# A change to a kernel

A Trainium2 kernel in raw Bass. Each change is traced through the code before it is run; then its result is given, and at the end why.

## The inputs

From the reference program:

~~~python
D_MODEL = 2048
BATCH = 1
SEQ = 256
DEPTH = 1
D_MIX = D_MODEL
D_POOL = D_MIX // 2
POOL_WINDOWS = (2, 4, 8, 16)
N_POOL_GROUPS = len(POOL_WINDOWS)
POOL_GROUP_DIM = D_POOL // N_POOL_GROUPS
D_GLA = D_MIX - D_POOL
GLA_HEADS = 4
GLA_DV = D_GLA // GLA_HEADS
GLA_DK_TOTAL = D_GLA // 2
GLA_DK = GLA_DK_TOTAL // GLA_HEADS
GLA_GATE_RANK = 16
GATE_LOGIT_NORMALIZER = 16.0
CHUNK = 64
D_IN = D_POOL + 2 * GLA_DK_TOTAL + 2 * D_GLA + GLA_GATE_RANK
D_FF = 5632
EPS = 1e-6
DEPTH_2 = 2
HEAD_DIM = 128
N_HEADS_A = D_MODEL // HEAD_DIM
N_KV_A = 4
ROT_DIM = HEAD_DIM // 4
IDX_HEADS = 16
IDX_DIM = 64
IDX_ROT = IDX_DIM // 4
TOPK_MAX = 256
N_HEADS_B = D_MODEL // HEAD_DIM
N_KV_B = 4
BLOCK_Q = 128
PLE_DIM = 256
ROPE_THETA = 500000.0
LN_EPS = 1e-5
N_A_LAYERS = DEPTH_2 // 2
N_B_LAYERS = DEPTH_2 - N_A_LAYERS
ALPHA = (2.0 * DEPTH_2) ** 0.25
BETA = (8.0 * DEPTH_2) ** -0.25
WIDTH_A = N_HEADS_A * HEAD_DIM
KVW_A = N_KV_A * HEAD_DIM
WIDTH_B = N_HEADS_B * HEAD_DIM
def setup_inputs(seed=0):
    out = dict(first_inputs(seed))
    for name, value in second_inputs(seed + 1).items():
        if name != "x":
            out[name + "_2"] = value
    return out
def setup_inputs(seed=0):
    import zlib
    import numpy as np
    out = dict(_drawn_inputs(seed))
    spreads = {}
    factors = {'ffn1_norm': 6.188,
     'mix_norm': 3.862,
     'b_alpha': 8.0,
     'gla_norm': 8.0,
     'ffn2_norm': 8.0,
     'final_norm': 3.204}
    for name, (base, spread) in spreads.items():
        noise = np.random.default_rng([zlib.crc32(name.encode()), seed]).standard_normal(out[name].shape)
        drawn = base * np.exp(spread * noise) if base else spread * noise
        out[name] = __import__('jax').numpy.asarray(drawn.astype(out[name].dtype))
    for name, factor in factors.items():
        out[name] = (out[name] * factor).astype(out[name].dtype)
    return out
~~~

## The kernel

This version passes the check below. Parts that the changes do not touch are left out, as marked.

~~~python
from contextlib import ExitStack
import numpy as np
import concourse.bass as bass
from concourse import mybir
F32 = mybir.dt.float32
F32R = mybir.dt.float32r
I32 = mybir.dt.int32
ALU = mybir.AluOpType
ACT = mybir.ActivationFunctionType
AX = mybir.AxisListType
P = 128
SEQ = 256
TT = SEQ // P
# ... lines 14 to 16 left out
NB = 512
HB = NB // 2
CH = 8
# ... lines 20 to 25 left out
HEADS, KVH, HD = 16, 4, 128
IH, ID = 16, 64
NSEL = 64
ROT, IROT = 16, 8
# ... lines 30 to 37 left out
def shape_constants():
# ... lines 39 to 52 left out
    consts = np.concatenate([np.asarray(m, np.float32) for m in mats] + [rows], axis=1)
# ... lines 54 to 56 left out
    return np.ascontiguousarray(consts, np.float32), np.ascontiguousarray(band, np.float32)
class Stage:
    def __init__(self, name, kind, n, tiles, pair, weights, width=NB):
# ... lines 60 to 62 left out
        self.before = {}
        self.ahead = []
# ... lines 65 to 72 left out
class Batch:
    def __init__(self, source, pair, kt, gain=None):
        self.source, self.pair, self.kt, self.gain = source, pair, kt, gain
        self.number = None
def paired_rounds(eng, stage, body):
    first = min(stage.n, 2) if stage.n > 4 else stage.n
    for k in range(first):
        body(k, k)
    if stage.n > first:
        with eng.Fori(0, (stage.n - first) // 2) as i:
            for u in range(2):
                body(i * 2 + (first + u), u)
def build(nc, A, out, upto=None):
    ctx = ExitStack()
    with ctx:
        def sb(name, shape, dt=F32):
            return ctx.enter_context(nc.sbuf_tensor(name, shape, dt))
        def overlaid(*groups):
            made = {}
            longest = max(groups, key=lambda g: sum(int(np.prod(s[1:])) for _, s, _ in g))
            for g in groups:
                if g is longest:
# ... lines 95 to 102 left out
        def sem(name):
            if name not in sems:
                sems[name] = ctx.enter_context(nc.semaphore(name))
            return sems[name]
        raw = sb("raw", [P, CH, 2, NB])
# ... lines 108 to 135 left out
        con = sb("con", [P, 7 * P + ROT + IROT])
        vrow = sb("vrow", [P, P])
        vec = sb("vec", [P, P])
        posi = sb("posi", [P, TT], I32)
        trig = sb("trig", [P, 6, TT, ROT + IROT])
# ... lines 141 to 143 left out
        def const(name):
            return con[:, CONST[name] * P:(CONST[name] + 1) * P]
# ... lines 146 to 155 left out
        def ffn(tag, w_in, w_out, xs, hs):
            w3 = w_in.rearrange("k (s f) -> k s f", s=2)
            got, f0 = [], 0
            for g, n in enumerate((8, 8, 6)):
# ... lines 160 to 163 left out
        W = A
        stages = ffn("ffn1", W["ffn1_w_in"], W["ffn1_w_out"], "P", "Q")
        M, A1, B1 = W["w_in_mix"], W["w_in_a_2"], W["w_in_b_2"]
        stages += [Stage("mix_pool", "project", 2, KT, "P", (M, 0, 0)),
# ... lines 168 to 172 left out
        stages += ffn("ffn2", W["ffn2_w_in"], W["ffn2_w_out"], "Q", "P")
        stages += [Stage("a_index", "project", 2, KT, "Q", (A1, 0, 5120)),
                   Stage("a_tail", "project", 1, KT, "Q", (A1, 0, 6144), 80),
                   Stage("a_kv", "project", 2, KT, "Q", (A1, 0, 2048)),
                   Stage("a_q", "project", 4, KT, "Q", (A1, 0, 0)),
# ... lines 178 to 187 left out
        if upto is not None:
            stages = stages[:[s.name for s in stages].index(upto) + 1]
        by_name = {s.name: s for s in stages}
        r = a = 0
        for s in stages:
            s.r0, s.a0 = r, a
            r, a = r + s.n, a + (4 if s.kind == "ple" else s.n)
        last = stages[-1]
        GAIN = dict(ffn1=0, mix=16, ffn2=32, final=48, pool=64, gla=72)
        def columns(buf, kt0=0):
            return lambda kt: [buf[:, t, (kt - kt0 + j) * P:(kt - kt0 + j + 1) * P] for j in range(2) for t in range(TT)]
        follows = {"ffn1_out2": ("P", "mix"), "mix_out": ("Q", "ffn2"), "ffn2_out2": ("Q", "final"), "gate0": ("P", None)}
        for n, s in enumerate(stages):
            nxt = stages[n + 1] if n + 1 < len(stages) else None
            if n == 0:
                s.ahead = [Batch(columns(h), "P", kt, GAIN["ffn1"]) for kt in range(0, KT, 2)]
            if s.name == "mix_out":
                s.before.setdefault(0, []).extend(Batch(columns(tm, 8), "P", kt, "gla") for kt in range(8, KT, 2))
# ... lines 206 to 212 left out
            if s.kind == "gate":
                made = [Batch(columns(h), s.pair, kt) for kt in range(0, KT, 2)]
                s.ahead, s.early = made[0:4], made[4:6]
# ... lines 216 to 226 left out
        for s in stages:
            for b in s.ahead:
                b.number, latest[b.pair, b.kt], n = n, n, n + 1
            for k in range(s.n):
                for c in range(CH):
                    if c == 2 and k == 0:
                        for b in s.early:
                            b.number, latest[b.pair, b.kt], n = n, n, n + 1
                    if c == 4:
                        for b in s.before.get(k, []):
                            b.number, latest[b.pair, b.kt], n = n, n, n + 1
# ... lines 238 to 243 left out
        def batches_of(s, k, peeled):
            got = list(s.before.get(k, [])) if peeled else []
            if s.kind == "ffn_in" and not (peeled and k == 0):
                got.append(("hid", k))
            return got
        def resolve(s, b, u):
            if isinstance(b, Batch):
                return b.number, b.number % 2, b.pair, b.kt, b.gain
# ... lines 252 to 262 left out
        plan("vec", 0)
# ... lines 264 to 270 left out
        if "a_kv" in by_name:
            for n, name in enumerate(("ik", "iq00", "iq01", "iq10", "iq11")):
# ... lines 273 to 277 left out
            for g in range(KVH):
                for name, m in (("qa0", 0), ("qa1", 1), ("l0", 2), ("l10", 3), ("l11", 0), ("pt0", 1), ("pt10", 2), ("pt11", 3),
# ... lines 280 to 309 left out
        def wait_freed(eng, name):
            b, n = uses[name]
            eng.wait_ge(freed_s[b], n + 1)
        landed = [sem(f"weights_landed_{c}") for c in range(CH)]
        hi_done, lo_done, chunk_used = sem("weights_hi_done"), sem("weights_lo_done"), sem("chunk_used")
# ... lines 315 to 322 stand in the diff
        def sums_done(eng, s, k):
            eng.wait_ge(chunk_used, (s.r0 + k) * CH + (CH + USED0))
        def attention_done(eng, stage):
            for t in range(TT):
                wait_freed(eng, f"{'oa' if stage == 'a_out' else 'ob'}{t}_{KVH - 1}")
        def angles(dve, link):
            posf = small[:, 72:74]
            dve.wait_ge(sem("pos_in"), 16)
            dve.wait_ge(const_in, 16)
            link(dve.tensor_copy(posf, posi[:, :]))
            ang, turns, left = (trig[:, i, :, :] for i in range(3))
            for t in range(TT):
                ins = dve.tensor_scalar(trig[:, 0, t, :], con[:, 7 * P:7 * P + ROT + IROT], posf[:, t:t + 1], None, ALU.mult)
            link(ins)
            link(dve.tensor_scalar(turns, ang, 1.0 / (2.0 * np.pi), MAGIC, ALU.mult, ALU.add))
            link(dve.tensor_scalar(turns, turns, MAGIC, None, ALU.subtract))
            link(dve.scalar_tensor_tensor(left, turns, -TWO_PI[0], ang, ALU.mult, ALU.add))
            for part in TWO_PI[1:]:
                link(dve.scalar_tensor_tensor(left, turns, -part, left, ALU.mult, ALU.add))
            dve.tensor_scalar(left, left, PI, -PI, ALU.min, ALU.max).then_inc(sem("trig_args"), 1)
        UQ, UK, UV = 1024, 1536, 2048
        def cols(t, first, n=P):
            return aq["u"][:, t, first:first + n]
        def gla_pe(pe, stage, k, c):
# ... lines 347 to 363 left out
            def chunk_states(n):
                t, half = n // 2, n % 2
                rows = slice(half * CHUNK, (half + 1) * CHUNK)
# ... lines 367 to 373 left out
            def outputs(t):
                for j in range(2):
# ... lines 376 to 378 left out
                    for hd in (2 * j, 2 * j + 1):
                        o = slice((hd % 2) * GDV, (hd % 2 + 1) * GDV)
# ... lines 381 to 387 left out
                                                skip_group_check=True)
                    filled(ins, f"og{t}{j}")
            step = (stage, k, c)
# ... lines 391 to 396 stand in the diff
                pool_sums(c)
                pool_maps(c - 1)
            elif step == ("mix_qk", 0, 4):
# ... lines 400 to 404 left out
            elif step == ("mix_qk", 0, 5):
# ... lines 406 to 410 left out
            elif step == ("mix_qk", 1, 1):
# ... lines 412 to 418 left out
            elif step == ("mix_v", 0, 1):
                pe.wait_ge(acc_free, by_name["mix_qk"].a0 + 2 + FREE0)
                for t in range(TT):
                    for name, first in (("qT", UQ), ("kT", UK)):
                        b = use(f"{name}{t}")
                        for hd in range(GH):
                            ins = pe.transpose(b[:, hd * P:(hd + 1) * P], cols(t, first + hd * P), ident)
                        filled(ins, f"{name}{t}")
            elif step == ("mix_v", 0, 5):
# ... lines 428 to 434 left out
            elif step == ("mix_gate", 0, 1):
                pe.wait_ge(acc_free, by_name["mix_v"].a0 + 2 + FREE0)
                chunk_states(0)
            elif step == ("mix_gate", 0, 2):
# ... lines 439 to 441 left out
            elif step == ("mix_gate", 0, 4):
                chunk_states(2)
            elif step == ("mix_gate", 0, 6):
                outputs(0)
            elif step == ("mix_gate", 0, 7):
                outputs(1)
        def gla_act(act, stage, k, c):
            pooled, ex, soft = ab["pooled"], ae["ex"], tm[:, :, 1536:2048]
            up, down = aq["u"][:, :, 0:512], aq["u"][:, :, 512:1024]
            step = (stage, k, c)
            if stage == "mix_qk" and k == 0 and c < 4:
                release(act.copy(pooled[:, c % 2, :, :], take(act, f"sum{c}")[:, :].rearrange("p (i n) -> p i n", i=2)), f"sum{c}")
            elif step == ("mix_qk", 0, 4):
                release(act.copy(ab["rt"][0:16, :], take(act, "rT")[0:16, 0:SEQ]), "rT")
            elif step == ("mix_qk", 0, 5):
                act.preload_act_table_set("natural_log_exp_and_others")
                n = 0
                for t in range(TT):
                    b = take(act, f"z{t}")
                    for src, func, scale, bias, dst in ((b[:, :], ACT.Abs, 1.0, 0.0, ex[:, t, :]), (ex[:, t, :], ACT.Exp, -1.0, 0.0, ex[:, t, :]),
# ... lines 462 to 464 left out
                        act.activation(dst, src, func, scale=scale, bias=bias).then_inc(sem("softplus_step"), 1)
                        n += 1
            elif step == ("mix_qk", 1, 1):
                for t in range(TT):
                    b = take(act, f"b{t}")
                    act.activation(up[:, t, :], b[:, :], ACT.Exp)
                    release(act.activation(down[:, t, :], b[:, :], ACT.Exp, scale=-1.0), f"b{t}")
                    release(act.activation(ex[:, t, :], take(act, f"suf{t}")[:, :], ACT.Exp), f"suf{t}")
            elif step == ("mix_gate", 0, 7):
# ... lines 474 to 484 left out
                act.activation(ostd, oss, ACT.Sqrt, bias=eps_c, scale=1.0 / GDV).then_inc(sem("head_root"), 1)
        def gla_heads_out(dve, j):
            dve.wait_ge(acc_free, by_name["mix_gate"].a0 + j + 1 + FREE0)
            for t in range(TT):
                b = take(dve, f"og{t}{j}")
                for i in range(2):
                    hd = 2 * j + i
                    v_ = slice(hd * GDV, (hd + 1) * GDV)
# ... lines 493 to 495 left out
        def gla_dve(dve, link, stage, k, c):
# ... lines 497 to 499 left out
            step = (stage, k, c)
            if stage == "mix_qk" and k == 0 and 1 <= c <= 4:
                g = c - 1
                b = take(dve, f"y{g}")
                for j in range(2):
                    s_ = GAIN["pool"] + 2 * g + j
                    ins = dve.tensor_scalar(aq["pool_out"][:, 2 * g + j, :], b[:, j * SEQ:(j + 1) * SEQ], vec[:, s_:s_ + 1], None, ALU.mult)
                release(ins, f"y{g}")
            elif step == ("mix_qk", 0, 7):
# ... lines 509 to 511 left out
            elif step == ("mix_qk", 1, 4):
# ... lines 513 to 520 left out
            elif step == ("mix_v", 0, 5):
# ... lines 522 to 526 left out
            elif stage == "mix_gate" and k == 0 and c in (1, 2, 4):
                n = (1, 2, 4).index(c)
                for j in range(2):
# ... lines 530 to 532 left out
                    else:
                        wait_freed(dve, f"kv{n - 1}{j}")
                        t, half = n // 2, n % 2
                        for hd in (2 * j, 2 * j + 1):
                            end = hd * P + half * CHUNK + CHUNK - 1
                            v_ = slice(hd * GDV, (hd + 1) * GDV)
# ... lines 539 to 541 left out
            elif step == ("mix_gate", 1, 1):
                dve.wait_ge(sem("head_root"), 1)
                link(dve.reciprocal(orstd, ostd))
                gla_heads_out(dve, 0)
        AK, AV, AI = 2048, 2560, 3072
        def group_of(first, gate, stage, k):
            if stage == first and k:
                return k - 1
            return KVH - 1 if stage == gate and k == 0 else None
        def index_use(n):
            return n // 8, n % 8 // 2 * 2, n % 2
        def index_step(stage, k, c):
            i = k * CH + c - 4 if stage == "a_kv" else -1
            return range(2 * i, 2 * i + 2) if 0 <= i < 8 else ()
        def attention_a_pe(pe, stage, k, c):
            proj, kt_, ikt = ap["a_proj"], ae["kt_a"], ae["ikt"]
            g = group_of("a_q", "a_gate", stage, k)
            step = (stage, k, c)
            if step == ("a_kv", 0, 2):
# ... lines 561 to 565 left out
            if stage == "a_kv" and k == 0 and c in (2, 3):
# ... lines 567 to 573 left out
            for n in index_step(stage, k, c):
# ... lines 575 to 579 left out
                b = use(f"x{n}")
                rows = slice(half * ID, (half + 1) * ID)
                for i in range(2):
# ... lines 583 to 589 stand in the diff
                    for i in range(4):
                        ins = pe.transpose(b[:, i * P:(i + 1) * P], proj[:, t, AK + i * P:AK + (i + 1) * P], ident)
                    filled(ins, f"ka{t}")
# ... lines 593 to 600 stand in the diff
                    filled(ins, f"qa{t}_{g}")
            if c == 2:
                for t in range(TT):
                    wait_freed(pe, f"ka{t}")
                for t, name, i0, n in ((0, "l0", 0, 4), (1, "l10", 0, 2), (1, "l11", 2, 2)):
                    wait_freed(pe, f"qa{t}_{g}")
                    S = P * (t + 1)
                    b = use(f"{name}_{g}")
                    for i in range(n):
# ... lines 610 to 617 stand in the diff
                        ins = pe.transpose(b[:, i * P:(i + 1) * P], ab[f"prob{t}"][:, i, st * P:(st + 1) * P], ident)
                    filled(ins, f"{name}_{g}")
            if c == 7:
                for t, names in ((0, ("pt0",)), (1, ("pt10", "pt11"))):
# ... lines 622 to 624 left out
                    for i in range(4):
                        for st in range(t + 1):
                            ins = pe.matmul(b[:, i * P:(i + 1) * P], ab["probt"][:, t + st, i * P:(i + 1) * P],
                                            proj[:, st, AV + g * P:AV + (g + 1) * P], start=(st == 0), stop=(st == t))
                    filled(ins, f"oa{t}_{g}")
        def attention_a_act(act, stage, k, c):
            proj = ap["a_proj"]
            g = group_of("a_q", "a_gate", stage, k)
            step = (stage, k, c)
            if step == ("a_kv", 0, 2):
                release(act.copy(ae["ikt"][:, :], take(act, "ik")[:, 0:SEQ]), "ik")
            if stage == "a_kv" and k == 0 and c in (2, 3):
# ... lines 637 to 639 left out
            for n in index_step(stage, k, c):
                S = P * (n // 8 + 1)
                b = take(act, f"x{n}")
# ... lines 643 to 649 stand in the diff
                return
            if c == 1:
                for t in range(TT):
                    release(act.copy(proj[:, t, g * NB:(g + 1) * NB], take(act, f"qa{t}_{g}")[:, :]), f"qa{t}_{g}")
            if c in (2, 3):
                t = c - 2
                act.wait_ge(sem("max_done"), 2 * g + t + 1)
                for i in range(4):
# ... lines 658 to 665 stand in the diff
            for t in range(TT):
                x1, x2 = view[t][:, :, 0:half], view[t][:, :, half:2 * half]
                cos = trig[:, 5, t, c0:c0 + half].unsqueeze(1).to_broadcast([P, heads, half])
                sin = trig[:, 3, t, c0:c0 + half].unsqueeze(1).to_broadcast([P, heads, half])
# ... lines 670 to 696 left out
        def attention_a_dve(dve, link, stage, k, c):
            tail, isc, work, am, proj = ae["index_tail"], ae["isc"], ae["iwork"], ae["amask"], ap["a_proj"]
            g = group_of("a_q", "a_gate", stage, k)
            step = (stage, k, c)
            if step == ("a_index", 0, 0):
                dve.wait_ge(sem("trig_done"), 1)
                link(dve.tensor_tensor(trig[:, 5, :, :], trig[:, 4, :, :], trig[:, 4, :, :], ALU.mult))
                dve.tensor_scalar(trig[:, 5, :, :], trig[:, 5, :, :], -2.0, 1.0, ALU.mult, ALU.add).then_inc(sem("cos_done"), 1)
                dve.wait_ge(sem("cos_done"), 1)
            if step == ("a_kv", 0, 0):
                dve.wait_ge(acc_free, by_name["a_tail"].a0 + 1 + FREE0)
                iw = tail[:, :, ID:ID + IH]
                link(dve.tensor_scalar(iw, iw, float(ID) ** -0.5 * float(IH) ** -0.5, None, ALU.mult))
            if stage == "a_kv" and k == 0 and c in (0, 1):
                dve.wait_ge(sem("final_in"), 16)
                dve.scalar_tensor_tensor(h[:, c, :], h[:, c, :], rstd[:, c:c + 1], bc[:, 0, :], ALU.mult, ALU.mult).then_inc(sem("residual_done"), 1)
            for n in index_step(stage, k, c):
# ... lines 714 to 716 left out
                for i in range(2):
# ... lines 718 to 723 left out
                    if i == 0:
                        link(ins)
                ins.then_inc(sem("relu_used"), 1)
                dve.wait_ge(sem("relu_used"), n + 1)
            turns = {("a_kv", 1, 1): (0, range(0, 4)), ("a_kv", 1, 3): (0, range(4, 8)), ("a_kv", 1, 5): (1, range(0, 3)),
                     ("a_kv", 1, 6): (1, range(3, 6)), ("a_kv", 1, 7): (1, range(6, 8))}.get(step)
            if turns:
                t = turns[0]
                S = P * (t + 1)
                for n in turns[1]:
# ... lines 734 to 736 left out
                    link(dve.max(top8, src))
                    link(dve.match_replace(work[:, t, 0:S], top8, src, TAKEN))
                if n == NSEL // 8 - 1:
                    link(dve.tensor_tensor(work[:, t, 0:S], work[:, t, 0:S], isc[:, t, 0:S], ALU.is_lt))
                    link(dve.scalar_tensor_tensor(work[:, t, 0:S], isc[:, t, 0:S], FAR * 0.5, work[:, t, 0:S], ALU.is_gt, ALU.mult))
                    link(dve.tensor_scalar(am[:, t, 0:S], work[:, t, 0:S], 1.0, 1.0e30, ALU.subtract, ALU.mult))
            if step == ("a_q", 0, 0):
                dve.wait_ge(acc_free, by_name["a_kv"].a0 + 2 + FREE0)
                view = [proj[:, t, AK:AK + NB].rearrange("p (a b) -> p a b", a=4) for t in range(TT)]
# ... lines 746 to 752 stand in the diff
            if c in (2, 3):
                t = c - 2
                S, per = P * (t + 1), 4 // (t + 1)
# ... lines 756 to 758 left out
                for j, name in enumerate(names):
# ... lines 760 to 767 left out
            if c == 7:
                for t in range(TT):
                    dve.wait_ge(sem("exp_done"), 2 * g + t + 1)
                    r_ = rsum[:, 2 * g + t, :]
                    link(dve.reciprocal(r_, r_))
# ... lines 773 to 776 left out
        PAIRS = ((0, 0), (1, 0), (1, 1))
# ... lines 778 to 785 left out
        def attention_b_pe(pe, stage, k, c):
# ... lines 787 to 795 left out
            if before is not None and c == 0:
                pe.wait_ge(sem("weights_masked"), 2 * before + 2)
                pe.wait_ge(sem("stick_exp"), 3 * before + 3)
                for t in range(TT):
                    b = use(f"ob{t}_{before}")
                    for i in range(4):
                        for st in range(t + 1):
                            ins = pe.matmul(b[:, i * P:(i + 1) * P], unit(t + st)[2][:, i * P:(i + 1) * P],
                                            proj[:, st, BV + before * P:BV + (before + 1) * P], start=(st == 0), stop=(st == t))
                    filled(ins, f"ob{t}_{before}")
            if g is None:
# ... lines 807 to 814 left out
            if c in (2, 3):
                for i in ((0, 1), (2,))[c - 2]:
                    t, st = PAIRS[i]
                    wait_freed(pe, f"kb{st}")
                    wait_freed(pe, f"qb{t}_{g}")
                    filled(pe.matmul(use(f"zb{i}_{g}")[:, :], proj[:, st, BK + g * P:BK + (g + 1) * P],
# ... lines 821 to 831 left out
        def attention_b_act(act, stage, k, c):
# ... lines 833 to 837 left out
            if g is None:
                return
            if c == 1:
                for t in range(TT):
                    release(act.activation(proj[:, t, g * NB:(g + 1) * NB], take(act, f"qb{t}_{g}")[:, :], ACT.Copy,
                                           scale=float(HD) ** -0.5), f"qb{t}_{g}")
                act.preload_act_table_set("natural_log_exp_and_others")
            if c in (2, 3):
                for i in ((0, 1), (2,))[c - 2]:
# ... lines 847 to 849 left out
                    for func, src, scale, bias in ((ACT.Abs, b[:, :], 1.0, 0.0), (ACT.Exp, a_, -1.0, 0.0), (ACT.Ln, a_, 1.0, 1.0)):
                        act.activation(a_, src, func, scale=scale, bias=bias).then_inc(sem("stick_log"), 1)
# ... lines 852 to 858 left out
        def attention_b_dve(dve, link, stage, k, c):
            g, before = group_of("b_q", "b_gate", stage, k), last_group(stage, k)
            if before is not None and c == 0:
                for t in range(TT):
                    release(dve.tensor_copy(tm[:, t, before * NB:(before + 1) * NB], take(dve, f"ob{t}_{before}")[:, :]), f"ob{t}_{before}")
            if g is None:
                return
            if c in (3, 4):
                for i in ((0, 1), (2,))[c - 3]:
# ... lines 868 to 870 left out
                    link(dve.scalar_tensor_tensor(sp_, b[:, :], 0.0, lo_, ALU.max, ALU.add))
# ... lines 872 to 898 left out
        def beside_dve(dve, link, stage, k, c):
            gla_dve(dve, link, stage, k, c)
            attention_a_dve(dve, link, stage, k, c)
            attention_b_dve(dve, link, stage, k, c)
        block = ctx.enter_context(nc.Block())
# ... lines 904 to 917 stand in the diff
                            if s.kind == "ffn_in":
                                src = w[lo:lo + n, i, bass.ds(n0 + k * HB, HB)].rearrange("(j p) f -> p j f", p=P)
# ... lines 920 to 926 left out
                            sp.dma_start(dst, src).then_inc(landed[c], 16)
                paired_rounds(sp, s, load)
            view = out.rearrange("a (t p) n -> p (a t) n", p=P)
            for k in range(4):
                if last.kind == "gate":
                    sp.wait_ge(acc_free, FREE0 + last.a0 + k + 1)
                elif k == 0:
                    sp.wait_ge(acc_free, FREE0 + a)
                sp.dma_start(view[:, :, k * NB:(k + 1) * NB], h[:, :, k * NB:(k + 1) * NB]).then_inc(sem("stored"), 16)
            sp.wait_ge(sem("stored"), 64)
        @block.gpsimd
        def _(pool):
            pool.dma_start(posi[:, :], A["positions_2"].rearrange("a (t p) -> p (a t)", p=P),
                           allow_slow_non_contiguous=True).then_inc(sem("pos_in"), 16)
            pool.dma_start(ab["walpha"][0:16, :], A["w_alpha"]).then_inc(sem("pool_in"), 16)
            pool.dma_start(ab["balpha"][0:1, :], A["b_alpha"]).then_inc(sem("pool_in"), 16)
            pool.dma_start(ae["band"][:, :, :, :], A["band"]).then_inc(sem("pool_in"), 16)
            pool.dma_start(ae["wpool"][:, :, :, :], A["w_pool"].rearrange("g (c p) d -> p g c d", p=P)).then_inc(sem("pool_in"), 16)
            if "a_index" in by_name:
                pool.wait_ge(chunk_used, by_name["mix_out"].r0 * CH + 1 + USED0)
                pool.dma_start(bc[:, 0, :], A["final_norm"].partition_broadcast(P)).then_inc(sem("final_in"), 16)
            if "a_kv" in by_name:
                mixer_a_pool(pool)
            for i, nm in enumerate(("a_out", "b_out")):
# ... lines 951 to 953 left out
                pool.dma_start(ae["ptm"][:, :, :], A["p_2"][i].rearrange("a (t p) n -> p (a t) n", p=P)).then_inc(sem("p_in"), 16)
                pool.dma_start(bc[:, 0, :], A["ln_g_2"][i].partition_broadcast(P)).then_inc(sem(f"ln_in_{i}"), 16)
                pool.dma_start(bc[:, 1, :], A["ln_b_2"][i].partition_broadcast(P)).then_inc(sem(f"ln_in_{i}"), 16)
# ... lines 957 to 959 left out
        def _(pe):
            pe.sem_inc(chunk_used, USED0)
            def transposes(s, b, u):
                number, parity, pair, kt, gain = resolve(s, b, u)
                dst = bank[4 + parity]
                if isinstance(b, Batch):
                    issued[0] = number + 1
                if not isinstance(b, Batch) or number >= 2:
                    pe.wait_ge(t_done, number - 1)
                if emitted[4 + parity]:
                    pe.wait_ge(freed_s[4 + parity], emitted[4 + parity])
                if isinstance(b, tuple):
                    pe.wait_ge(acc_free, s.a0 + b[1] + FREE0)
                    src = [hid[:, (u - 1) % 2, t, j * P:(j + 1) * P] for j in range(2) for t in range(TT)]
                elif isinstance(b.source, tuple):
                    pe.wait_ge(acc_free, s.a0 + FREE0)
                    src = [hid[:, b.source[0], t, j * P:(j + 1) * P] for j in range(2) for t in range(TT)]
                else:
                    src = b.source(kt)
                for n, piece in enumerate(src):
                    ins = pe.transpose(dst[:, n * P:(n + 1) * P], piece, ident)
                ins.then_inc(t_full, 1)
# ... lines 982 to 992 left out
            def multiply(s, k, u, c, dst, t_first, t_last):
                tiles = s.chunk_tiles(c)
                pe.wait_ge(lo_done, (s.r0 + k) * CH + (c + 1 + LO0))
                xh, xl = pair_hi[s.pair], pair_lo[s.pair]
                for j, kt in enumerate(tiles):
                    for t in range(TT):
                        o = dst[t][:, 0:s.width]
                        wh, wl = whi[:, c % SPLIT, j, 0:s.width], wlo[:, c % SPLIT, j, 0:s.width]
                        xht, xlt = xh[:, kt, t * P:(t + 1) * P], xl[:, kt, t * P:(t + 1) * P]
                        pe.matmul(o, xht, wh, start=(kt == t_first), stop=False)
                        pe.matmul(o, xht, wl, start=False, stop=False)
                        ins = pe.matmul(o, xlt, wh, start=False, stop=(kt == t_last))
# ... lines 1005 to 1018 stand in the diff
                        if b.kt % 4 == 0:
                            pe.wait_ge(sem(f"normed_{s.name}"), b.kt // 4 + 1)
                        transposes(s, b, 0)
                def round_(k, u):
                    peeled = isinstance(k, int)
# ... lines 1024 to 1026 left out
                    tiles = [kt for c in range(CH) for kt in s.chunk_tiles(c)]
                    for c in range(CH):
                        if c == 2 and peeled and k == 0 and s.early:
# ... lines 1030 to 1032 left out
                        if c == 4:
                            todo = batches_of(s, k, peeled)
                            if peeled and s.before.get(k):
# ... lines 1036 to 1041 stand in the diff
                            if c % 2 == 0:
                                pe.wait_ge(acc_free, s.a0 + j + 1)
                        if peeled and k == 0:
# ... lines 1045 to 1048 left out
                        ins.then_inc(chunk_used, 1)
                        if peeled:
                            beside_pe(pe, s.name, k, c)
# ... lines 1052 to 1063 stand in the diff
                w = width_of(s, k)
                act.copy(whi[:, c % SPLIT, 0:n, 0:w], raw[:, c, 0:n, 0:w]).then_inc(hi_done, 1)
            def operand_hi(s, b, u):
                number, parity, pair, kt, gain = resolve(s, b, u)
                act.wait_ge(t_full, number + 1)
                src = bank[4 + parity]
                dst = pair_hi[pair]
                if gain is None:
                    act.copy(dst[:, bass.ds(kt, 2), :], src[:, :].rearrange("p (j n) -> p j n", j=2)).then_inc(t_hi, 1)
                else:
                    for j in range(2):
                        g = GAIN["gla"] + j if gain == "gla" else gain + kt + j
                        ins = act.activation(dst[:, kt + j, :], src[:, j * SEQ:(j + 1) * SEQ], ACT.Copy, scale=vec[:, g:g + 1])
                    ins.then_inc(t_hi, 1)
            squared = [0]
            def squares(blk):
                if squared[0]:
                    act.wait_ge(sem("squares_done"), squared[0])
                squared[0] += 1
                for t in range(TT):
# ... lines 1084 to 1090 stand in the diff
                act.wait_ge(sem("rstd_done"), n + 1)
            def evacuate(s, k, u):
                peeled = isinstance(k, int)
                pair = [acc_par(s, u, t) for t in range(TT)]
                full_at = s.a0 + k + 1
                if s.kind == "ffn_in":
                    sums_done(act, s, k)
                    for t in range(TT):
                        ins = act.activation(sg[:, u, t, :], pair[t][:, 0:HB], ACT.Silu, scale=rstd[:, t:t + 1])
                    ins.then_inc(silu_done, 1)
                elif s.name in ("ffn1_out2", "mix_out", "ffn2_out2"):
                    act.wait_ge(acc_free, full_at + FREE0)
                    squares(k)
                elif s.kind == "project":
                    sums_done(act, s, k)
                    width = s.width
                    for t in range(TT):
                        func, dst = placed(s, k, t)
                        scale = rstd[:, t:t + 1] if s.name[0] != "b" else 1.0
                        ins = act.activation(dst, pair[t][:, 0:width], func, scale=scale)
                    ins.then_inc(acc_free, 1)
                elif s.kind in ("gate", "head_gate"):
                    sums_done(act, s, k)
                    act.wait_ge(acc_free, full_at - 1 + FREE0)
                    for t in range(TT):
                        if s.kind == "gate":
                            ins = act.activation(sgw[:, t, :], pair[t][:, :], ACT.Sigmoid)
                        else:
                            ins = act.activation(sgw[:, t, :], pair[t][:, :], ACT.Silu,
                                                 scale=rstd[:, t:t + 1] if s.name[0] == "a" else 1.0)
                    ins.then_inc(silu_done, 1)
            def placed(s, k, t):
# ... lines 1123 to 1128 left out
                buf, first = dict(mix_pool=(aq["u"], 0), mix_qk=(aq["u"], 1024), mix_v=(aq["u"], 2048),
                                  a_index=(ap["a_proj"], 3072), a_kv=(ap["a_proj"], 2048), a_q=(ap["a_proj"], 0),
                                  b_kv=(aq["b_proj"], 2048), b_q=(aq["b_proj"], 0))[s.name]
                return ACT.Copy, buf[:, t, first + k * NB:first + (k + 1) * NB]
# ... lines 1133 to 1151 stand in the diff
                    for b in s.ahead:
# ... lines 1153 to 1160 stand in the diff
                            for b in s.early:
                                operand_hi(s, b, u)
                    for b in batches_of(s, k, peeled):
                        operand_hi(s, b, u)
                def first_half(k, kind, peeled):
                    for c in range(4):
                        split_hi(s, k, c, 1 if kind == "ple" else 2)
                        if peeled:
                            beside_act(act, s.name, k - 1, c + 4)
                def round_(k, u):
                    peeled = isinstance(k, int)
                    second_half(k, u)
                    if s.kind == "ple":
                        act.wait_ge(sem("mean_var_done"), 1 if s.name == "ple0" else 2)
                        act.activation(std, mv[:, :, 1], ACT.Sqrt, bias=lneps_c).then_inc(sem("ln_root_done"), 1)
                        for j in range(4):
                            act.wait_ge(chunk_used, s.r0 * CH + 2 * (j + 1) + USED0)
# ... lines 1178 to 1180 left out
                    if not (peeled and k == s.n - 1 and nxt is None):
                        first_half(k + 1, nxt.kind if peeled and k == s.n - 1 else s.kind, peeled)
                    if peeled and k == 0 and s.name in NORMED:
# ... lines 1184 to 1189 stand in the diff
                paired_rounds(act, s, round_)
        @block.vector
        def _(dve):
# ... lines 1193 to 1196 left out
            def link(ins):
# ... lines 1198 to 1200 left out
            def split_lo(s, k, c, n):
                dve.wait_ge(hi_done, (s.r0 + k) * CH + (c + 1))
# ... lines 1203 to 1205 left out
            def operand_lo(s, b, u):
                number, parity, pair, kt, gain = resolve(s, b, u)
                dve.wait_ge(t_hi, number + 1)
                src, hi_, lo_ = bank[4 + parity], pair_hi[pair], pair_lo[pair]
                if gain is None:
                    dve.tensor_tensor(lo_[:, bass.ds(kt, 2), :], src[:, :].rearrange("p (j n) -> p j n", j=2),
                                      hi_[:, bass.ds(kt, 2), :].bitcast(F32), ALU.subtract).then_inc(t_done, 1)
                else:
                    for j in range(2):
                        g = GAIN["gla"] + j if gain == "gla" else gain + kt + j
                        ins = dve.scalar_tensor_tensor(lo_[:, kt + j, :], src[:, j * SEQ:(j + 1) * SEQ], vec[:, g:g + 1],
                                                       hi_[:, kt + j, :].bitcast(F32), ALU.mult, ALU.subtract)
                    ins.then_inc(t_done, 1)
# ... lines 1219 to 1224 left out
            def evacuate(s, k, u):
# ... lines 1226 to 1233 left out
                elif s.kind in ("ffn_out", "mix_out", "ln_out"):
# ... lines 1235 to 1243 left out
                    if s.kind == "ln_out":
# ... lines 1245 to 1247 left out
                        link(ins)
# ... lines 1249 to 1254 left out
                elif s.kind == "gate":
# ... lines 1256 to 1258 left out
                    link(ins)
# ... lines 1260 to 1263 left out
            def silu_before(s):
                return sum(q.n for q in stages[:stages.index(s)] if q.kind in ("ffn_in", "gate", "head_gate"))
            def norm_block(i, gate, k):
                cols = slice(k * NB, (k + 1) * NB)
# ... lines 1268 to 1270 left out
                link(ins)
# ... lines 1272 to 1275 left out
            def layer_norm(i, gate):
                link(dve.bn_aggr(mv[:, 0, :], bn[:, 0, :, :]))
                dve.bn_aggr(mv[:, 1, :], bn[:, 1, :, :]).then_inc(sem("mean_var_done"), 1)
                dve.wait_ge(sem("ln_root_done"), i + 1)
                link(dve.reciprocal(rstd, std))
                dve.wait_ge(sem(f"ln_in_{i}"), 32)
                for k in range(3):
                    norm_block(i, gate, k)
            dve.memset(eps_c, EPS)
# ... lines 1285 to 1296 stand in the diff
                    for b in s.ahead:
                        operand_lo(s, b, 0)
                if s.kind == "gate":
                    norm_block(0 if s.name == "gate0" else 1, s.name, 3)
                if s.name == "mix_out":
                    gla_heads_out(dve, 1)
                    for c in range(4):
                        dve.wait_ge(sem("pool_split_hi"), c + 1)
                        dve.tensor_tensor(pair_lo["P"][:, 2 * c:2 * c + 2, :], aq["pool_out"][:, 2 * c:2 * c + 2, :],
# ... lines 1306 to 1312 stand in the diff
                        if c == 5 and peeled and k == 0:
                            for b in s.early:
                                operand_lo(s, b, u)
                    for b in batches_of(s, k, peeled):
                        operand_lo(s, b, u)
                    if s.kind == "ple":
                        layer_norm(0 if s.name == "ple0" else 1, "gate0" if s.name == "ple0" else "gate1")
                    if not (peeled and k == s.n - 1 and nxt is None):
                        kind = nxt.kind if peeled and k == s.n - 1 else s.kind
                        for c in range(4):
                            split_lo(s, k + 1, c, 1 if kind == "ple" else 2)
                            if peeled:
                                beside_dve(dve, link, s.name, k, c + 4)
# ... lines 1326 to 1331 stand in the diff
        'b_alpha', 'gla_norm', 'w_out_mix', 'ffn2_norm', 'ffn2_w_in', 'ffn2_w_out', 'final_norm', 'p_2',
        'positions_2', 'w_in_a_2', 'w_o_a_2', 'w_kv_b_2', 'w_in_b_2', 'w_o_b_2', 'ln_g_2', 'ln_b_2', 'w_ple_2',
        'w_ple_gate_2']
_ONE_LAYER = {'ffn1_w_in', 'ffn1_w_out', 'w_in_mix', 'w_pool', 'w_alpha', 'w_out_mix', 'ffn2_w_in', 'ffn2_w_out',
              'w_in_a_2', 'w_o_a_2', 'w_in_b_2', 'w_o_b_2'}
def kernel(**inputs):
# ... lines 1338 to 1343 left out
    given["consts"], given["band"] = shape_constants()
# ... lines 1345 to 1352 left out
~~~

## The check

Each version is built for the chip and then run in the instruction-level simulator with its race detector on. The run must end, and the outputs must be finite and agree with the reference within bounds. A version can fail by a data race, a semaphore race, a deadlock, NaN or inf, wrong values, a read of memory that it has not written, or a refusal by the build. The simulator fills memory that was never written with NaN and refuses most reads of bytes that still belong to an earlier tile.

## Change 1, to the kernel above

~~~diff
--- before.py
+++ after.py
@@ -315,8 +315,7 @@
         acc_free = sem("acc_free")
         t_full, t_hi, t_done = sem("transposed"), sem("operand_hi_done"), sem("operand_done")
         silu_done = sem("silu_done")
-        const_in, x_in = sem("const_in"), sem("x_in")
-        side_in = sem("side_in")
+        ident_in, const_in = sem("ident_in"), sem("const_in")
         LO0, USED0, FREE0 = CH, SPLIT, 2
         def width_of(s, k):
             return stages[stages.index(s) + 1].width if isinstance(k, int) and k == s.n else s.width
@@ -391,6 +390,7 @@
             if step == ("mix_qk", 0, 0):
                 pe.wait_ge(sem("pool_in"), 64)
                 pe.wait_ge(sem("ones_done"), 1)
+                pe.wait_ge(const_in, 16)
                 pe.wait_ge(acc_free, by_name["mix_decay"].a0 + 1 + FREE0)
                 pool_sums(0)
             elif stage == "mix_qk" and k == 0 and c in (1, 2, 3):
@@ -583,7 +583,7 @@
                     x = AI + (pair0 + i) * P
                     ins = pe.matmul(b[:, i * S:(i + 1) * S], proj[rows, t, x:x + P], ikt[rows, 0:S], start=True, stop=True)
                 filled(ins, f"x{n}")
-            if step == ("a_q", 0, 2):
+            if step == ("a_q", 0, 5):
                 pe.wait_ge(sem("head_rotation_step"), 2 * TT)
                 for t in range(TT):
                     b = use(f"ka{t}")
@@ -593,8 +593,8 @@
             if g is None:
                 return
             if c == 1:
-                pe.wait_ge(sem("head_rotation_step"), 2 * TT * (g + 2))
-                for t in range(TT):
+                for t in range(TT):
+                    pe.wait_ge(sem("head_rotation_step"), 2 * TT * (g + 1) + 2 * (t + 1))
                     b = use(f"qa{t}_{g}")
                     for i in range(4):
                         ins = pe.transpose(b[:, i * P:(i + 1) * P], proj[:, t, g * NB + i * P:g * NB + (i + 1) * P], ident)
@@ -610,8 +610,8 @@
                         x = g * NB + (i0 + i) * P
                         ins = pe.matmul(b[:, i * S:(i + 1) * S], proj[:, t, x:x + P], kt_[:, g, 0:S], start=True, stop=True)
                     filled(ins, f"{name}_{g}")
-            if c == 5:
-                for t, name, st in ((0, "pt0", 0), (1, "pt10", 0), (1, "pt11", 1)):
+            if c in (5, 6):
+                for t, name, st in (((0, "pt0", 0),), ((1, "pt10", 0), (1, "pt11", 1)))[c - 5]:
                     pe.wait_ge(sem("exp_done"), 2 * g + t + 1)
                     b = use(f"{name}_{g}")
                     for i in range(4):
@@ -643,7 +643,7 @@
                 if n >= 2:
                     act.wait_ge(sem("relu_used"), n - 1)
                 release(act.activation(sgw[:, n % 2, 0:2 * S], b[:, 0:2 * S], ACT.Relu), f"x{n}")
-            if step == ("a_q", 0, 2):
+            if step == ("a_q", 0, 5):
                 for t in range(TT):
                     release(act.copy(ae["kt_a"][:, :, t * P:(t + 1) * P], take(act, f"ka{t}")[:, :].rearrange("p (a n) -> p a n", a=4)), f"ka{t}")
             if g is None:
@@ -658,8 +658,8 @@
                     pr = ab[f"prob{t}"][:, i, :]
                     ins = act.activation(pr, pr, ACT.Exp, bias=nmax[:, t, i:i + 1], accum_out=rsum[:, 2 * g + t, i:i + 1])
                 ins.then_inc(sem("exp_done"), 1)
-            if c == 5:
-                for i, name in enumerate(("pt0", "pt10", "pt11")):
+            if c in (5, 6):
+                for i, name in (((0, "pt0"),), ((1, "pt10"), (2, "pt11")))[c - 5]:
                     release(act.copy(ab["probt"][:, i, :], take(act, f"{name}_{g}")[:, :]), f"{name}_{g}")
         rotated = dict(head_rotation=0, index_rotation=0)
         def rotate(eng, view, heads, half, c0, tmp, tag):
@@ -746,7 +746,7 @@
                 rotate(dve, view, 4, ROT, 0, ae["rope_a"], "head_rotation")
             if g is None:
                 return
-            if c == 0:
+            if c == -1:
                 dve.wait_ge(acc_free, by_name["a_q"].a0 + g + 1 + FREE0)
                 view = [proj[:, t, g * NB:(g + 1) * NB].rearrange("p (a b) -> p a b", a=4) for t in range(TT)]
                 rotate(dve, view, 4, ROT, 0, ae["rope_a"], "head_rotation")
@@ -904,14 +904,15 @@
         @block.sync
         def _(sp):
             xv = A["x"].rearrange("a (t p) n -> p (a t) n", p=P)
-            for k in range(4):
-                sp.dma_start(h[:, :, k * NB:(k + 1) * NB], xv[:, :, k * NB:(k + 1) * NB]).then_inc(sem(f"x_in_{k}"), 16)
             for s in stages:
                 w, k0, n0 = s.weights
                 def load(k, u):
                     for c in range(CH):
                         tiles = s.chunk_tiles(c)
                         lo, n = k0 + tiles[0] * P, len(tiles) * P
+                        if s is stages[0] and isinstance(k, int) and k == 0 and c % 2 == 0:
+                            x_ = slice(c // 2 * NB, (c // 2 + 1) * NB)
+                            sp.dma_start(h[:, :, x_], xv[:, :, x_]).then_inc(sem(f"x_in_{c // 2}"), 16)
                         sp.wait_ge(lo_done, (s.r0 + k) * CH + (c + 1))
                         col = n0 + (c // 2) * NB if s.kind == "ple" else n0 + k * NB
                         for i in range(2):
@@ -1005,14 +1006,13 @@
                 return ins
             def prev_of(s):
                 return stages[stages.index(s) - 1]
-            pe.wait_ge(const_in, 16)
+            pe.wait_ge(ident_in, 16)
             pe.wait_ge(sem("vrow_in"), 96)
             filled(pe.transpose(use("vec")[:, 0:GAINS], vrow[0:GAINS, :], ident[0:GAINS, 0:GAINS]), "vec")
             for s in stages:
                 if s is stages[0]:
-                    for b in s.ahead:
-                        if b.kt % 4 == 0:
-                            pe.wait_ge(sem(f"x_in_{b.kt // 4}"), 16)
+                    for b in s.ahead[:2]:
+                        pe.wait_ge(sem("x_in_0"), 16)
                         transposes(s, b, 0)
                 elif s.kind == "gate":
                     for b in s.ahead:
@@ -1036,6 +1036,9 @@
                                 middle_wait(s, k)
                             for b in todo:
                                 transposes(s, b, u)
+                        if s is stages[0] and peeled and k == 0 and c + 2 < CH:
+                            pe.wait_ge(sem(f"x_in_{(c + 2) // 2}"), 16)
+                            transposes(s, s.ahead[c + 2], u)
                         if s.kind == "ple":
                             j = c // 2
                             dst = [acc(s.a0 + j, t) for t in range(TT)]
@@ -1052,12 +1055,13 @@
                 paired_rounds(pe, s, round_)
         @block.scalar
         def _(act):
-            act.dma_start(con[:, :], A["consts"]).then_inc(const_in, 16)
+            act.dma_start(con[:, 0:P], A["consts"][:, 0:P]).then_inc(ident_in, 16)
             for name, row in (("ffn1_norm", 0), ("mix_norm", 16), ("ffn2_norm", 32), ("final_norm", 48),
                               ("pool_scale", 64), ("gla_norm", 72)):
                 v = A[name] if len(A[name].shape) == 1 else A[name].rearrange("a n -> (a n)")
                 v = v.rearrange("(r n) -> r n", n=P)
                 act.dma_start(vrow[row:row + v.shape[0], :], v).then_inc(sem("vrow_in"), 16)
+            act.dma_start(con[:, P:], A["consts"][:, P:]).then_inc(const_in, 16)
             def split_hi(s, k, c, n):
                 act.wait_ge(landed[c], (s.r0 + k) * 32 + 32)
                 act.wait_ge(chunk_used, (s.r0 + k) * CH + (c + 1))
@@ -1084,7 +1088,6 @@
                     ins = act.activation(sgw[:, t, :], h[:, t, blk * NB:(blk + 1) * NB], ACT.Square,
                                          accum_out=parts[:, t, blk:blk + 1])
                 ins.then_inc(sem("squares_done"), 1)
-            stat = [0]
             def root(n):
                 act.wait_ge(sem("sumsq_done"), n + 1)
                 act.activation(std, ssq, ACT.Sqrt, bias=eps_c, scale=1.0 / D).then_inc(sem("root_done"), 1)
@@ -1133,19 +1136,10 @@
             act.wait_ge(sem("cleared"), 1)
             act.wait_ge(sem("vrow_in"), 96)
             release(act.copy(vec[:, 0:GAINS], take(act, "vec")[:, 0:GAINS]), "vec")
-            for k in range(4):
-                act.wait_ge(sem(f"x_in_{k}"), 16)
-                squares(k)
             s0 = stages[0]
             for c in range(4):
+                operand_hi(s0, s0.ahead[c], 0)
                 split_hi(s0, 0, c, 2)
-            for b in s0.ahead:
-                operand_hi(s0, b, 0)
-            nstat = 1
-            pending_root = 0
-            act.wait_ge(sem("trig_args"), 1)
-            act.activation(trig[:, 3, :, :], trig[:, 2, :, :], ACT.Sin)
-            act.activation(trig[:, 4, :, :], trig[:, 2, :, :], ACT.Sin, scale=0.5).then_inc(sem("trig_done"), 1)
             for n, s in enumerate(stages):
                 nxt = stages[n + 1] if n + 1 < len(stages) else None
                 if s is not s0:
@@ -1153,8 +1147,14 @@
                         operand_hi(s, b, 0)
                 def second_half(k, u):
                     peeled = isinstance(k, int)
+                    first = s is s0 and peeled and k == 0
                     for c in range(4, CH):
+                        if first:
+                            operand_hi(s, s.ahead[c], u)
                         split_hi(s, k, c, 1 if s.kind == "ple" or s.tiles == 12 else 2)
+                        if first:
+                            act.wait_ge(sem(f"x_in_{c - 4}"), 16)
+                            squares(c - 4)
                         if peeled:
                             beside_act(act, s.name, k, c - 4)
                         if c == 5 and peeled and k == 0:
@@ -1184,6 +1184,10 @@
                         root(NORMED.index(s.name))
                     if s.kind != "ple":
                         evacuate(s, k, u)
+                    if s is s0 and peeled and k == 1:
+                        act.wait_ge(sem("trig_args"), 1)
+                        act.activation(trig[:, 3, :, :], trig[:, 2, :, :], ACT.Sin)
+                        act.activation(trig[:, 4, :, :], trig[:, 2, :, :], ACT.Sin, scale=0.5).then_inc(sem("trig_done"), 1)
                 if s.name == "mix_out":
                     for c in range(4):
                         act.copy(pair_hi["P"][:, 2 * c:2 * c + 2, :], aq["pool_out"][:, 2 * c:2 * c + 2, :]).then_inc(sem("pool_split_hi"), 1)
@@ -1285,12 +1289,10 @@
             dve.memset(lneps_c, LN_EPS).then_inc(sem("cleared"), 1)
             s0 = stages[0]
             for c in range(4):
+                operand_lo(s0, s0.ahead[c], 0)
                 split_lo(s0, 0, c, 2)
             wait_freed(dve, "vec")
             dve.memset(vrow[:, :], 1.0).then_inc(sem("ones_done"), 1)
-            for b in s0.ahead:
-                operand_lo(s0, b, 0)
-            angles(dve, link)
             for n, s in enumerate(stages):
                 nxt = stages[n + 1] if n + 1 < len(stages) else None
                 if s is not s0:
@@ -1306,7 +1308,11 @@
                                           pair_hi["P"][:, 2 * c:2 * c + 2, :].bitcast(F32), ALU.subtract).then_inc(sem("pool_split"), 1)
                 def round_(k, u):
                     peeled = isinstance(k, int)
+                    if peeled:
+                        beside_dve(dve, link, s.name, k, -1)
                     for c in range(4, CH):
+                        if s is s0 and peeled and k == 0:
+                            operand_lo(s, s.ahead[c], u)
                         split_lo(s, k, c, 1 if s.kind == "ple" or s.tiles == 12 else 2)
                         if peeled:
                             beside_dve(dve, link, s.name, k, c - 4)
@@ -1326,6 +1332,8 @@
                     if peeled and k == 0 and s.name in NORMED:
                         rms(NORMED.index(s.name))
                     evacuate(s, k, u)
+                    if s is s0 and peeled and k == 0:
+                        angles(dve, link)
                 paired_rounds(dve, s, round_)
     return stages
 _INS = ['x', 'ffn1_norm', 'ffn1_w_in', 'ffn1_w_out', 'mix_norm', 'w_in_mix', 'w_pool', 'pool_scale', 'w_alpha',
~~~

### Trace

1. Hunks in order.
 - Semaphores: `x_in`, `side_in` dropped; `ident_in` added.
 - `gla_pe` at `("mix_qk", 0, 0)`: new wait on `const_in`.
 - `ka` transposes and copies move from `a_q` c=2 to c=5 on PE and ACT.
 - `qa` waits on `head_rotation_step` per t.
 - `pt0` stays at c=5; `pt10`, `pt11` go to c=6, PE and ACT.
 - The DVE q rotation moves from c=0 to c=-1.
 - SP: x loads interleave with the first weight loads.
 - PE: two transposes up front, the other six inside round 0.
 - ACT: constants DMA split in two; squares, operand_hi and the Sin pair move into rounds 0 and 1; dead counters removed.
 - DVE: operand_lo interleaved, `angles` after round 0, and a new call `beside_dve(dve, link, s.name, k, -1)` in every peeled round.

2. SP. Do the x loads stall behind a weight wait? Each x DMA is issued before `sp.wait_ge(lo_done, c + 1)` of round 0. `LO0 = CH` is the base of the count: `multiply` waits for `c + 1 + LO0`, so a start value of 8 covers c=0..7. Four x loads go out, at c=0,2,4,6, with columns `c // 2 * NB`. They are outside any Fori because k is an int. No stall.

3. PE transposes against x. `ahead[0:2]` are kt 0,2, columns 0..511, block 0, under `x_in_0`. At c=0,1: `ahead[2]`, `ahead[3]`, kt 4,6, block 1, wait index 1. At c=2,3: kt 8,10, index 2. At c=4,5: kt 12,14, index 3. Every source column is covered.

4. Can the interleave deadlock? Transpose c+2 waits `t_done >= c + 1`, meaning batch c is done. DVE supplies that with `operand_lo(ahead[c])`, after ACT's `operand_hi(ahead[c])`, which needs transpose c, issued at PE step c-2. For c=4: PE transposes batch 4 before multiply(2), after multiply(1), whose `lo_done` came from DVE step 1. ACT `split_hi(4)` needs `chunk_used >= 5`, which is chunk 4-SPLIT done. SPLIT is not printed, but for SPLIT 2 the wanted chunk 2 follows transpose 4, and for 4 it is chunk 0. The last, c=7, has batch 7 transposed at step 5. No cycle appears. The t_done wait in lines 1045 to 1048 is left out, but DVE does operand_lo(c) before split_lo(c), and multiply(c) waits on the latter.

5. Squares. ACT waits `x_in_{c - 4}` and runs `squares(0..3)` in round 0, before `root` of the same round. `eps_c` is covered by `cleared`. The rms wait is not printed; four increments still arrive before root needs them.

6. Constants. PE's early use is `ident`, behind `ident_in`; `CONST`'s order is left out, so that ident fills columns 0:P rests on an unseen line. Other matrices: PE waits `const_in` before the first GLA step, and DVE waits it inside `angles`, before any mix stage. ACT queues both DMAs, each on its own semaphore.

7. Angles and Sin. DVE increments `trig_args` after round 0, ACT waits on it at the end of round 1, and `trig_done` is read at `("a_index", 0, 0)`. Stage 0 has n=8, so rounds 0 and 1 are peeled. This holds.

8. Attention counts. K rotation gives `head_rotation_step` 4. For g=0, t=0,1 the PE wants 6 and 8, two increments per t, in DVE order. For g=3 it wants 18 and 20. `ka` filled at `a_q` k=0 c=5 precedes the first wait_freed at k=1 c=2. The `pt` split keeps fill and release order on both engines. The q rotation at c=-1 waits `acc_free` for its block, which ACT supplies in the previous round. All consistent.

9. The new step c=-1 reaches every helper in `beside_dve`. Which conditions accept -1? `1 <= c <= 4`, `c in (2, 3)` and the step tuples do not. What of `index_step`? It is `i = k * CH + c - 4 if stage == "a_kv" else -1`, then `range(2 * i, 2 * i + 2) if 0 <= i < 8`.
 - a_kv, k=0, c=-1: i = -5, empty.
 - a_kv, k=0, c=7: i = 3, n = 6,7.
 - a_kv, k=1, c=-1: i = 8 - 1 - 4 = 3, n = 6,7 again.
 - a_kv, k=1, c=0: i = 4, n = 8,9.
 Stage a_kv has n=2, so k=1 is peeled and the call is made. PE and ACT have no c=-1 step, so only DVE repeats its body for n=6 and 7.

10. Effect on semaphores. After k=0 c=7 `relu_used` is 8. The repeat adds two more, making 10. The DVE guard `dve.wait_ge(sem("relu_used"), n + 1)` asks 7 and 8 in the repeat, and 9 and 10 for n=8,9: already met, so from one n to the next the DVE updates of the scores have no completion wait. The Trainium skill's VectorE page says the DRAIN between two Vector instructions does not make a same-engine read-after-write safe.

11. Effect on `sgw`. ACT writes `sgw[:, n % 2, 0:2 * S]` after `relu_used >= n - 1`. For n=8 the value wanted is 7, met by the first pass over n=6. The DVE repeat of n=6 consumes slot 0 and that of n=7 slot 1. Is ACT's n=8 write to slot 0 ordered after the repeat by anything else? ACT gets there through `split_hi(s, 1, 4)` (`landed`, `chunk_used`) and `take(x8)`, which PE fills at its step (a_kv, 1, 0). None of these printed waits needs a DVE instruction from the c=-1 call; the `split_lo` for k=1, c=0..3 precedes that call. The operands in lines 718 to 723 are left out, but `relu_used` exists to say that this slot has been read. ACT's write and DVE's second read are therefore unordered.

12. It continues. For n=10 ACT wants 9, and 10 is already there, so ACT may overwrite slot 0 before DVE has read the n=8 values. Every later trip, to n=15, runs two counts early.

13. Values as well: n=6,7 belong to t=0 (`n // 8` = 0), heads 12 to 15. Where the body accumulates, those heads count twice in `isc`, which could change the selection.

14. Weighing. The startup reordering closes by the waits in steps 2 to 7, and the attention moves by step 8. The fault is the repeated index step at (a_kv, 1, -1). It leaves `sgw` and the score updates from one n to the next without order and may also double-count. The lack of order holds on every schedule and is met by the race detector during a_kv, before any output is compared. No wait hangs, since the counts only run high. The forecast is a data race.

Verdict before the run: it fails with a data race (chance of passing: 4 in 100).

### Result

The version failed with a data race.

~~~text
RaceCondition: Single-core race (core 0)
READ(vec) without proper synchronization with prior op WRITE(vec) which is Activation instruction #9, but this READ is only synchronized with Activation instructions through #0.
Prior Instruction I-16178 : ACT TensorCopy wait:S[bank_full_6]>=1 out=[dt.float32@vec_set:[[128, 128], [1, 74]]] in=[dt.float32@bank6_set:[[512, 128], [1, 74]]]  update:S[bank_freed_6]++1
Current Instruction I-16180 : ACT Activation wait:S[transposed]>=1 out=[dt.float32r@p_hi_set:[[4096, 128], [1, 256]]] in=[dt.float32@bank4_set:[[512, 128], [1, 256]], 0, dt.float32@vec_set:[[128, 128], [1, 1]], 0] func=ActivationFunctionType.Copy 
~~~

## Trying a fix

The message names two instructions of ACT. I-16178, Activation instruction #9, is `release(act.copy(vec[:, 0:GAINS], ...), "vec")`: it waits for `bank_full_6` at 1, writes 74 columns of `vec` and raises `bank_freed_6`. I-16180 waits for `transposed` at 1 and reads one `vec` column as its scale: the first `operand_hi(s0, s0.ahead[c], 0)`. Its wait covers only the PE transpose. The change removed the four `squares(k)` calls between them, whose later waits on `squares_done` covered the copy as well. A repair has to make ACT wait for its own copy; `wait_freed(act, "vec")` does, once for all batches, and DVE follows through `t_hi`. Step 9's repeated index step, which this run did not reach, is also real: `index_step("a_kv", 1, -1)` gives 6 and 7 again. Refusing negative `c` there removes it.

~~~diff
--- before.py
+++ after.py
@@ -552,5 +552,5 @@
             return n // 8, n % 8 // 2 * 2, n % 2
         def index_step(stage, k, c):
-            i = k * CH + c - 4 if stage == "a_kv" else -1
+            i = k * CH + c - 4 if stage == "a_kv" and c >= 0 else -1
             return range(2 * i, 2 * i + 2) if 0 <= i < 8 else ()
         def attention_a_pe(pe, stage, k, c):
@@ -1137,4 +1137,5 @@
             act.wait_ge(sem("vrow_in"), 96)
             release(act.copy(vec[:, 0:GAINS], take(act, "vec")[:, 0:GAINS]), "vec")
+            wait_freed(act, "vec")
             s0 = stages[0]
             for c in range(4):
~~~

The wait asks `bank_freed_6` for the increment that the copy itself makes, so it cannot hang, and every later scale read on ACT comes after it. With the index guard each n from 0 to 15 runs once and `relu_used` again matches its waits. The remaining risk is in left-out lines: the order of `CONST`, the `small` columns that the later `angles` call writes, and the increments inside `rotate`. The printed waits close, so a pass is likely. Chance of passing: 80 in 100.

The patched version passed the check.

The run confirms that the patched version passes; it was not run on a chip. Both hunks cure rather than quiet the check: ACT now waits for its own copy, and DVE takes each `index_step` number once. All the moves of the change stay; ACT gives up only the overlap of the first `operand_hi` with the end of the copy. The two hunks ran together, so the `c >= 0` guard is not proven alone. Limiting the call with -1 to `attention_a_dve` would leave `index_step` wrong.

## Why change 1 failed

A same-engine read needs a wait or an explicit drain that covers the completion of the write; order in the queue and a wait on another engine's earlier work do not give it. The race detector applies this rule. In the kernel before the change, the cover came by chance from a wait on a later ACT instruction.

The second fault has its own rule. A step number that is flattened over rounds, as in `k * CH + c - 4`, lets a new step below 0 fall on the last step of the round before. A helper called there has to refuse it.

A chip may be exposed to the first fault. The Trainium skill's VectorE page reports a ScalarE accumulator output read stale as the next op's `scale` when no semaphore stands between. This is a plain copy, and the wait for `transposed` may hide the latency (not run).

The trace in hindsight. The forecast was right, but by a wrong cause. Steps 9 to 11 decided it, through the repeated `index_step`; the reported race is at startup.
Step 14 is false twice. "The startup reordering closes by the waits in steps 2 to 7": none of those steps traced ACT's write and read of `vec`, and none of those waits covers it. The fault reported is not the one "met by the race detector during a_kv": the reported pair comes before round 0.
Step 1 is inexact on ACT: only the last four `operand_hi` calls of the first stage move into round 0; the first four run before it, interleaved with `split_hi`, and the reported read is the first of these.
The arithmetic of steps 9, 10 and 12 recounts correctly. The patched version lacks this second fault, since `index_step` now demands `c >= 0`; its effect was not seen in a run. Steps 11 and 13 leaned on left-out operands, step 6 on the order of `CONST`, and step 4 on `SPLIT`.

To carry over. When work is moved away from between a write and a same-engine read, list the waits that leave with it, including waits on the engine's own semaphores, and check that the read still waits for the write's completion. A per-partition `scale` operand needs this check as much as the main input.
